# A change to a kernel

A Trainium2 kernel in raw Bass. Each change is traced through the code before it is run; then its result is given, and at the end why.

## The inputs

From the reference program:

~~~python
D_MODEL = 1024
BATCH = 1
SEQ = 512
DEPTH = 1
NSA_HEADS = 8
NSA_KV_GROUPS = 2
NSA_HPG = NSA_HEADS // NSA_KV_GROUPS
NSA_HEAD_DIM = 64
CMP_BLOCK = 32
CMP_STRIDE = 16
CMP_HIDDEN = 256
SLC_BLOCK = 64
SLC_COUNT = 16
WINDOW = 512
Q_BLOCK = 128
ROPE_THETA = 500000.0
ROPE_DIM = NSA_HEAD_DIM // 4
RET_HEADS = 4
RET_HEAD_DIM = 128
RET_CHUNK = 128
RET_ROT_BASE = 10000.0
MLP_HIDDEN = 4 * D_MODEL
NORM_EPS = 1e-6
NEG = -1e30
BIG = 1e30
NSA_Q_W = NSA_HEADS * NSA_HEAD_DIM
NSA_KV_W = NSA_KV_GROUPS * NSA_HEAD_DIM
RET_W = RET_HEADS * RET_HEAD_DIM
IN_SIZES = (NSA_Q_W, NSA_KV_W, NSA_KV_W, NSA_KV_W, NSA_KV_W, NSA_KV_W, NSA_KV_W, 3 * NSA_HEADS,
            RET_W, RET_W, RET_W, RET_W, D_MODEL, D_MODEL)
IN_WIDTH = sum(IN_SIZES)
DEPTH_2 = 2
N_A_LAYERS = DEPTH_2 // 2
N_B_LAYERS = DEPTH_2 - N_A_LAYERS
MLSTM_HEADS = 8
MLSTM_QK_DIM = D_MODEL // 2 // MLSTM_HEADS
MLSTM_V_DIM = D_MODEL // MLSTM_HEADS
MLSTM_CHUNK = 64
MLSTM_IN = sum(MLSTM_SPLITS)
D_FF = 2816
def setup_inputs(seed=0):
    out = dict(first_inputs(seed))
    for name, value in second_inputs(seed + 1).items():
        if name != "x":
            out[name + "_2"] = value
    return out
def setup_inputs(seed=0):
    import zlib
    import numpy as np
    out = dict(_drawn_inputs(seed))
    spreads = {}
    factors = {'cmp_pos_k': 8.0}
    for name, (base, spread) in spreads.items():
        noise = np.random.default_rng([zlib.crc32(name.encode()), seed]).standard_normal(out[name].shape)
        drawn = base * np.exp(spread * noise) if base else spread * noise
        out[name] = __import__('jax').numpy.asarray(drawn.astype(out[name].dtype))
    for name, factor in factors.items():
        out[name] = (out[name] * factor).astype(out[name].dtype)
    return out
~~~

## The kernel

This version passes the check below. Parts that the changes do not touch are left out, as marked.

~~~python
from contextlib import ExitStack
import numpy as np
import concourse.bass as bass
from concourse import mybir
F32, F32R = mybir.dt.float32, mybir.dt.float32r
BF16, I32 = mybir.dt.bfloat16, mybir.dt.int32
ACT = mybir.ActivationFunctionType
ALU = mybir.AluOpType
AX_X = mybir.AxisListType.X
P = 128
S = 512
D = 1024
KT = D // P
TT = S // P
# ... lines 15 to 18 left out
HD, HQ, KV = 64, 8, 2
RH, RD = 4, 128
CB, CS, CH = 32, 16, 256
# ... lines 22 to 27 left out
FH, FD = 16, 64
# ... lines 29 to 40 left out
        self.sem = sem
        self.n = 0
def shape_constants():
# ... lines 44 to 48 left out
    half, rot = 8, 16
# ... lines 50 to 67 left out
    at, off = {}, 0
    for k, v in c.items():
        at[k] = (off, off + v.shape[1])
# ... lines 71 to 96 left out
def packed_weights(inputs):
# ... lines 98 to 107 left out
    def rows(name, a, start, groups):
        half = a.shape[0] // 2
# ... lines 110 to 147 left out
def build(nc, io, at):
    top = ExitStack()
    with top:
# ... lines 151 to 199 left out
        def big_tiles(i, first=0, tiles=KT, dt=F32):
            src = big[i] if dt == F32 else big_halves[i]
            return src[:, first * S:(first + tiles) * S].rearrange("p (k s) -> p k s", s=S)
        bank = [top.enter_context(nc.psum_tensor(f"bank{i}", [P, 512], F32)) for i in range(8)]
# ... lines 204 to 210 left out
        products_done, evacuated = tally("products_done"), tally("evacuated")
# ... lines 212 to 221 left out
        positions_in, high_staged, den_ready = (tally(n) for n in ("positions_in", "high_staged", "den_ready"))
# ... lines 223 to 225 left out
        staged, scores_ready, max_ready, probs_ready = (tally(n) for n in ("staged", "scores_ready", "max_ready", "probs_ready"))
# ... lines 227 to 233 left out
        cmp_pe, cmp_dve, cmp_act, tables_dve, tables_act = (tally(n) for n in ("cmp_pe", "cmp_dve", "cmp_act", "tables_dve", "tables_act"))
        swapped, decays_in = [tally(f"swapped{n}") for n in range(5)], [tally(f"decays_in{r}") for r in range(2)]
        rotated, second_in = tally("rotated"), tally("second_in")
# ... lines 237 to 255 left out
        def load(eng, spec, b, slot, q):
            n = spec.forms[q][0] * spec.forms[q][1]
            src = spec.packed[b, :, 0:n] if isinstance(b, int) else spec.packed[bass.ds(b, 1), :, 0:n].rearrange("o p n -> (o p) n")
# ... lines 259 to 281 left out
        def hi_part(act, spec, nxt, b, q, m, half=None):
# ... lines 283 to 303 left out
        def lo_part(dve, spec, nxt, b, q, m, half=None):
# ... lines 305 to 324 left out
        def finish(spec):
# ... lines 326 to 362 left out
        def run(*stages):
            uses = {e for s in stages for e in s}
            with nc.Block(no_gpsimd_drain="gpsimd" not in uses) as block:
                if "sync" in uses:
                    @block.sync
                    def _(sp):
# ... lines 369 to 371 left out
                if "scalar" in uses:
                    @block.scalar
                    def _(act):
# ... lines 375 to 377 left out
                if "vector" in uses:
                    @block.vector
                    def _(dve):
# ... lines 381 to 383 left out
                if "gpsimd" in uses:
                    @block.gpsimd
                    def _(pool):
# ... lines 387 to 389 left out
                if "tensor" in uses:
                    @block.tensor
                    def _(pe):
# ... lines 393 to 397 left out
        def dense(name, chunks, early_dve=none, late_dve=none, early_act=none, late_act=none, tile_ready=None,
# ... lines 399 to 402 left out
            between = between or {}
# ... lines 404 to 531 left out
        def dense_rows(name, evac_dve=None, evac_act=None, late_dve=none, late_act=none, between=None, xs=None, tile_ready=None):
            spec, nxt, m = specs[name], after(name), marks()
            between = between or {}
            xs = xs or a_tiles
            tiles, width = spec.forms[0]
            def rows(fn):
# ... lines 538 to 543 left out
                            eng.wait_ge(rows_done.sem, m["rows"] + g * (TT - 1) + t + 1)
# ... lines 545 to 608 left out
        def high(act, k, vec, src=xT):
            act.activation(a_hi[:, k, :], src[:, k, :], ACT.Copy, scale=vec(k)).then_inc(split_hi_done.sem, 1)
        def low(dve, k, vec, b_hi, src=xT):
# ... lines 612 to 616 left out
        def split_gained(vec, src):
            b_hi, b_lo, b_pr = split_hi_done.n, split_lo_done.n, products_done.n
# ... lines 619 to 628 left out
        def pre_root():
            b_s, b_r, b_i, b_sp = sums_ready.n, root_ready.n, inv_ready.n, spread_ready.n
# ... lines 631 to 650 left out
        def add_and_split(vec, also=None):
            b_sq, b_sum, b_hi, b_lo, b_up, b_ho = squared.n, summed.n, split_hi_done.n, split_lo_done.n, updated.n, half_out.n
            each = 1 if also is None else 2
# ... lines 654 to 665 left out
                dve.wait_ge(halves_done.sem if last else products_done.sem, m["half"] + KT // 4 if last else m["prod"] + b + 1)
# ... lines 667 to 709 left out
        def rows_post(name, y, post, xs, ready, low_bank, add, pre, ahead_act=next_weights, ahead_dve=next_weights,
# ... lines 711 to 725 left out
            b_hi, b_lo, b_xt, b_xc, b_st = split_hi_done.n, split_lo_done.n, x_turned.n, x_copied.n, stored.n
# ... lines 727 to 907 left out
            def low_pair(dve, pair):
                for i, k in enumerate(order):
                    dve.wait_ge(split_hi_done.sem, b_hi + KT * pair + i + 1)
                    cols, half = slice((k % 2) * 2 * P, (k % 2 + 1) * 2 * P), slice(2 * P * pair, 2 * P * (pair + 1))
# ... lines 912 to 991 left out
        def first_tiles():
            for t in led:
                t.n = LEAD
            b_hi, b_lo, b_sq, b_sum = split_hi_done.n, split_lo_done.n, squared.n, summed.n
# ... lines 996 to 1107 left out
            return {"sync": sync, "gpsimd": gpsimd, "tensor": warm_up}, constants, dict(ahead_act=ahead_act, ahead_dve=ahead_dve, tile_ready=halves_ready(b_hi, b_lo),
                                                          between={(1, 7): end_of_first, (1, 11): in_second}, halved=True)
        def scaled_to(dst, scale=1.0):
            def early(dve, b, slot, m):
                dve.wait_ge(products_done.sem, m["prod"] + b + 1)
                for c in range(2):
                    out, src = dst[:, bass.ds(b * 2 + c, 1), :], bank[2 * slot + c][:, None, :]
# ... lines 1115 to 1118 left out
                ins.then_inc(evacuated.sem, 1)
            return early
        def copy_to(dst):
            def early(dve, b, slot, m):
# ... lines 1123 to 1125 left out
                ins.then_inc(evacuated.sem, 1)
            return early
        def add_to(dst):
            def early(dve, b, slot, m):
# ... lines 1130 to 1133 left out
                ins.then_inc(evacuated.sem, 1)
            return early
        def scaled_by(dst, scale):
            def early(dve, b, slot, m):
# ... lines 1138 to 1140 left out
                ins.then_inc(evacuated.sem, 1)
# ... lines 1142 to 1146 left out
        def rope_tables(work, pos_i, freq, cos, sin):
# ... lines 1148 to 1171 left out
            def act_part(act):
# ... lines 1173 to 1177 left out
                act.activation(sin[:, :], sin[:, :], ACT.Copy, scale=const[:, a0 + freq + 1:a0 + freq + 2]).then_inc(tables_act.sem, 1)
# ... lines 1179 to 1187 left out
        def attention(turns_n, q_of, k_of, v_of, static, space, factor, finish, together, lent, probs, free, key_bias=None, ends=None):
            GROUPS = (((0, 0), (1, P)), ((2, 0),), ((3, 0),))
            G, LAG, pairs = len(GROUPS), 3, 2 * turns_n
            groups = G * pairs
            probs_t = [lent[0:2], lent[2:4]]
            def turned_keys(p, e, j):
                return probs_t[p][e][:, j, j * P:S] if j < 3 else probs_t[p][e][:, 1, 0:P]
            score_bank, turn_bank, out_bank = bank[0:4], bank[4:6], (bank[7], bank[6])
            b_st, b_s, b_m, b_p, b_hi = staged.n, scores_ready.n, max_ready.n, probs_ready.n, high_staged.n
            b_n, b_t, b_c, b_o, b_d = weighted.n, probs_turned.n, probs_copied.n, out_ready.n, out_done.n
# ... lines 1198 to 1210 stand in the diff
                return 2 * (TT * (u // G) + sum(len(x) for x in GROUPS[:u % G]))
            def prob(u, e):
                return probs[2 * (u % 3) + e]
            def column(x, u, r, e):
# ... lines 1215 to 1218 left out
            def last_of(u):
                return u is not None and u % G == G - 1
            def tensor(pe):
                def score(u):
                    n = u // G
                    q, k = held[n]
                    out = [score_bank[2 * (u % 2) + e] for e in range(2)]
                    if u < 2:
                        pe.wait_ge(evacuated.sem, b_e - 1 + u)
                    if u % G == 0:
# ... lines 1229 to 1239 stand in the diff
                    for i, w, at in members(u):
                        for e in range(2):
                            last = pe.matmul(out[e][:, at + i * P:at + w], ident_b[:, :], bias_b[:, :], start=False, stop=(i, at) == GROUPS[u % G][-1])
                    last.then_inc(scores_ready.sem, 1)
                def turn(u):
                    if u == 0:
                        pe.wait_ge(rows_out.sem, b_ro)
                        pe.wait_ge(cmp_dve.sem, b_cd)
                    pe.wait_ge(weighted.sem, b_n + parts_until(u + 1))
                    for e in range(2):
                        if u >= 1:
                            pe.wait_ge(probs_copied.sem, b_c + 2 * u + e - 1)
                        for i, w, at in members(u):
                            for j in range(at, at + w, P):
                                last = pe.transpose(turn_bank[e][:, j:j + P], prob(u, e)[:, j:j + P], ident)
                        last.then_inc(probs_turned.sem, 1)
                def values(u):
# ... lines 1257 to 1262 left out
                    for j in range(TT):
                        for e in range(2):
                            rows = slice(64 * e, 64 * e + 64)
                            last = pe.matmul(out[rows, j * P:S], vals[:, j, rows], turned_keys(p, e, j),
# ... lines 1267 to 1269 left out
                def step(s, unit):
                    if unit(0) is not None:
                        score(unit(0))
                    if unit(LAG) is not None:
                        turn(unit(LAG))
                    if last_of(unit(LAG + 1)):
# ... lines 1276 to 1291 stand in the diff
                    if u >= 3:
                        dve.wait_ge(probs_ready.sem, b_p + parts_until(u - 2))
                    for e in range(2):
                        for r, (i, w, at) in enumerate(members(u)):
                            last = dve.tensor_reduce(column(neg_max, u, r, e), score_bank[2 * (u % 2) + e][:, at:at + w], AX_X, ALU.max,
                                                     negate=True)
                        last.then_inc(max_ready.sem, 1)
                def weigh(u):
                    n, count = u // G, 2 * len(members(u))
# ... lines 1301 to 1303 left out
                    for r, (i, w, at) in enumerate(members(u)):
                        for e in range(2):
                            x, scale = prob(u, e)[:, at:at + w], column(row_sum, u, r, e)
                            if factor is None:
# ... lines 1308 to 1311 left out
                def take(u):
                    n, p = u // G, u // G % 2
# ... lines 1314 to 1318 left out
                    finish(dve, n, out_bank[0 if together else p]).then_inc(out_done.sem, 1)
                def step(s, unit):
                    if unit(0) is not None:
                        maximum(unit(0))
                    if unit(1) is not None:
                        weigh(unit(1))
                    if last_of(unit(LAG + 2)):
                        take(unit(LAG + 2))
                    if s % G == 0 and unit(0) is not None and s // G + 1 < pairs:
# ... lines 1328 to 1344 stand in the diff
                    if u >= 3:
                        act.wait_ge(probs_turned.sem, b_t + 2 * u - 4)
                    for e in range(2):
                        act.wait_ge(max_ready.sem, b_m + 2 * u + e + 1)
                        for r, (i, w, at) in enumerate(members(u)):
                            act.activation(prob(u, e)[:, at:at + w], score_bank[2 * (u % 2) + e][:, at:at + w], ACT.Exp,
                                           bias=column(neg_max, u, r, e), accum_out=column(row_sum, u, r, e)).then_inc(probs_ready.sem, 1)
                def copy(u):
                    n, p = u // G, u // G % 2
                    if n >= 2:
                        act.wait_ge(out_ready.sem, b_o + n - 1)
                    for e in range(2):
                        act.wait_ge(probs_turned.sem, b_t + 2 * u + e + 1)
                        for i, w, at in members(u):
                            if i == 3:
                                act.activation(turned_keys(p, e, 3), turn_bank[e][:, 3 * P:4 * P], ACT.Copy)
                            m = min(i + 1, 3)
                            last = act.activation(probs_t[p][e][:, 0:m, i * P:(i + 1) * P],
                                                  turn_bank[e][:, at:at + m * P].rearrange("p (j t) -> p j t", t=P), ACT.Copy)
                        last.then_inc(probs_copied.sem, 1)
                def step(s, unit):
                    if s % G == 0 and unit(0) is not None and s // G + 1 < pairs:
                        stage_high(act, s // G + 1)
# ... lines 1368 to 1372 left out
            staged.n += staged_for(pairs - 1)
            high_staged.n += staged_for(pairs - 1)
            scores_ready.n += groups
            for t in (probs_ready, weighted):
                t.n += 2 * TT * pairs
            for t in (max_ready, probs_turned, probs_copied):
# ... lines 1379 to 1385 stand in the diff
                return x
            names = "abcd"[:len(shape)]
            return x.rearrange(f"p ({' '.join(names)}) -> p {' '.join(names)}", **dict(zip(names[1:], shape[1:])))
        def first_projections(o, vg, gate, tables, first_attention):
            qk, rqk = big_tiles(0), big_tiles(2)
            w1 = [big[1 + s][:, 0:KT * S].rearrange("p (j n) -> p j n", n=CH) for s in range(2)]
            pe_rows, w2, pe_t = region(2048, 2, P)[0:CB // 2], region(2304, 2, 2, HD), region(2560, 2, CB // 2)
            hid, hid_k, hid_v = region(2592, CH), region(2848, 2, KV, CB), region(2976, 2, KV, 4 * CB)
            v_blk, k_cmp, mx, coef = region(3488, KV, 4, HD), region(4000, CB), region(4032, KV, TT, 4), region(4064, KV, TT, 4)
            blk = big[3][:, 0:2048].rearrange("p (s j g c) -> p s j g c", s=2, j=CB // 2, g=KV)
            sc = big[3][:, 2048:3072].rearrange("p (g i h c) -> p g i h c", g=KV, i=TT, h=4)
            probs_t = big[3][:, 3072:4096].rearrange("p (g s) -> p g s", g=KV)
            work = [big_tiles(3)[:, n, :] for n in range(3)]
            cos, sin = (big_tiles(3)[:, n, :] for n in (4, 5))
# ... lines 1400 to 1407 left out
            def partners(pool, n, dst, src):
                for base in (0, 64):
                    for a, b in ((0, 8), (8, 0)):
                        pool.dma_start(dst[base + a:base + a + 8], src[base + b:base + b + 8]).then_inc(swapped[n].sem, 16)
            e_q = evacuated.n
            def swaps(pool):
                pool.wait_ge(pool_step.sem, b_pool + 3)
                pool.wait_ge(evacuated.sem, e_q + 2)
                partners(pool, 1, q_swapped[:, :, :], qk[:, 0:4, :])
                pool.wait_ge(tables_act.sem, 3)
                pool.memset(blk[:, :, :, :, NC:CB], 0.0).then_inc(pool_step.sem, 1)
                pool.wait_ge(evacuated.sem, e_q + 4)
                partners(pool, 2, k_swapped[:, 1:3, :], qk[:, 6:8, :])
            def first_swap(act, b, slot, m):
                if b == 0:
                    act.wait_ge(pool_step.sem, b_pool + 3)
                    act.wait_ge(evacuated.sem, e_q + 3)
                    partners(act, 0, k_swapped[:, 0:1, :], qk[:, 4:5, :])
            b_rot = rotated.n
# ... lines 1427 to 1430 left out
            def rotate_one(dve, n):
# ... lines 1432 to 1434 left out
                rotate(dve, x, y, cos, sin).then_inc(rotated.sem, 1)
            p0, d0, a0 = cmp_pe.n, cmp_dve.n, cmp_act.n
            b_in = [t.n for t in inputs_in]
            def positions_turned(pe):
# ... lines 1439 to 1441 left out
                last.then_inc(cmp_pe.sem, 1)
            def halves_swapped(pe):
                pe.wait_ge(evacuated.sem, e_q + 3)
                pe.wait_ge(rotated.sem, b_rot + 1)
                pe.matmul(bank[0][:, :], cst("swap_ret"), qk[:, 4, :], start=True, stop=True)
                pe.matmul(bank[1][:, :], cst("swap_ret"), qk[:, 5, :], start=True, stop=True).then_inc(cmp_pe.sem, 1)
            def hidden(pe):
                pe.wait_ge(evacuated.sem, e_q + 4)
                pe.wait_ge(pool_step.sem, b_pool + 4)
                lag = 6
                for n in range(CB // 2 + lag):
                    for s, j in ((0, n), (1, n - lag)):
                        if j == 0:
                            pe.wait_ge(inputs_in[1 + s].sem, b_in[1 + s] + 16)
                            pe.wait_ge(cmp_dve.sem, d0 + s + 1)
# ... lines 1457 to 1459 left out
                last.then_inc(cmp_pe.sem, 1)
            def hidden_turned(pe):
                pe.wait_ge(cmp_act.sem, a0 + 1)
                pe.wait_ge(rows_out.sem, b_rows)
                for t in range(2):
                    last = pe.transpose(bank[5][:, t * P:(t + 1) * P], hid[:, t * P:(t + 1) * P], ident)
                last.then_inc(cmp_pe.sem, 1)
            def keys(pe):
                pe.wait_ge(second_in.sem, 32)
                pe.wait_ge(cmp_act.sem, a0 + 2)
                for g in range(KV):
                    for t in range(2):
                        last = pe.matmul(bank[4][64 * g:64 * g + 64, 0:CB], w2[:, 0, t, :], hid_k[:, t, g, :], start=t == 0, stop=t == 1)
                last.then_inc(cmp_pe.sem, 1)
            def compressed_values(pe):
                pe.wait_ge(cmp_act.sem, a0 + 3)
                for g in range(KV):
# ... lines 1477 to 1492 stand in the diff
                    for i in range(TT):
                        last = pe.transpose(bank[5 + g][:, i * P:(i + 1) * P], sc[:, g, i, :, :].rearrange("p h c -> p (h c)"), ident)
                    last.then_inc(cmp_pe.sem, 1)
            def outputs(pe):
                pe.wait_ge(cmp_dve.sem, d0 + 10)
                for h in range(4):
                    for g in range(KV):
                        last = pe.matmul(bank[4 + h][64 * g:64 * g + 64, :], v_blk[:, g, h, :], probs_t[:, g, :], start=True, stop=True)
                    last.then_inc(cmp_pe.sem, 1)
            def blocks(dve):
                dve.wait_ge(pool_step.sem, b_pool + 4)
                dve.wait_ge(cmp_pe.sem, p0 + 2)
                for s in range(2):
                    for g in range(KV):
                        for h in range(2):
                            half = slice(64 * h, 64 * h + 64)
                            src = qk[half, 4 + s, :] if g == h else bank[s][half, :]
# ... lines 1510 to 1513 left out
                    last.then_inc(cmp_dve.sem, 1)
            def keys_values(dve):
                dve.wait_ge(cmp_pe.sem, p0 + 5)
                dve.tensor_copy(k_cmp[:, :], bank[4][:, 0:CB]).then_inc(cmp_dve.sem, 1)
                dve.wait_ge(cmp_pe.sem, p0 + 6)
# ... lines 1519 to 1521 left out
                last.then_inc(cmp_dve.sem, 1)
            def softmax(dve):
                bias = cst("cmp_bias").rearrange("p (i c) -> p i c", c=CB)[:, :, None, :].broadcast_to([P, TT, 4, CB])
                for g in range(KV):
                    dve.wait_ge(cmp_pe.sem, p0 + 8)
# ... lines 1527 to 1531 left out
                    dve.tensor_tensor(sc[:, g, :, :, :], sc[:, g, :, :, :], mx[:, g, :, :, None].broadcast_to([P, TT, 4, CB]),
                                      ALU.subtract).then_inc(cmp_dve.sem, 1)
                for g in range(KV):
# ... lines 1535 to 1543 left out
                    dve.tensor_tensor(sc[:, g, :, :, :], sc[:, g, :, :, :], coef[:, g, :, :, None].broadcast_to([P, TT, 4, CB]),
                                      ALU.mult).then_inc(cmp_dve.sem, 1)
            def probs_copied_dve(dve):
                for g in range(KV):
                    dve.wait_ge(cmp_pe.sem, p0 + 9 + g)
                    dve.tensor_copy(probs_t[:, g, :], bank[5 + g][:, :]).then_inc(cmp_dve.sem, 1)
            def outputs_copied(dve):
                for h in range(4):
                    dve.wait_ge(cmp_pe.sem, p0 + 11 + h)
                    last = dve.tensor_copy(o[:, h, :], bank[4 + h][:, :])
                last.then_inc(cmp_dve.sem, 1)
            def hidden_act(act):
                act.wait_ge(cmp_pe.sem, p0 + 3)
                act.activation(hid[:, :], bank[2][:, 0:CH], ACT.Silu).then_inc(cmp_act.sem, 1)
            def hidden_copies(act):
                act.wait_ge(cmp_pe.sem, p0 + 4)
                turned_hid = bank[5][:, 0:2 * P].rearrange("p (t s g c) -> p t s g c", t=2, s=2, c=CB)
                act.activation(hid_k[:, :, :, :], turned_hid[:, :, 0, :, :], ACT.Copy).then_inc(cmp_act.sem, 1)
# ... lines 1562 to 1564 left out
            def exponentials(act):
                for g in range(KV):
                    act.wait_ge(cmp_dve.sem, d0 + 5 + g)
# ... lines 1568 to 1591 left out
            def kcvc_late(dve, b, slot, m):
                if b == 0:
                    dve.wait_ge(cmp_pe.sem, p0 + 1)
                    dve.tensor_copy(pe_t[:, :, :], bank[6][:, 0:CB].rearrange("p (s j) -> p s j", s=2))
# ... lines 1596 to 1599 left out
            stages.append(dense("kcvc", two_chunks(a_tiles), scaled_to(qk[:, 4:8, :]), kcvc_late, none, first_swap,
                                ahead_dve=kcvc_ahead_dve, ahead_act=kcvc_ahead_act,
                                between={(0, 8): positions_turned}))
            stages.append({"sync": large_loads})
            def take_rows(dve, g, t):
                return dve.tensor_scalar(vg[:, t, :], bank[4 + t][:, 0:280], inv_col[:, t:t + 1], None, ALU.mult)
# ... lines 1606 to 1612 stand in the diff
                act.wait_ge(rows_out.sem, b_rows)
                act.activation(gate[:, :, :], vg[:, :, 256:280], ACT.Sigmoid)
            def ahead_dve(dve, second_block):
                second_block()
                keys_values(dve)
            def rqk_late_dve(dve, b, slot, m):
                if b == 0:
                    softmax(dve)
# ... lines 1621 to 1626 stand in the diff
            def rqk_late_act(act, b, slot, m):
# ... lines 1628 to 1643 stand in the diff
            def finish(dve, n, out):
# ... lines 1645 to 1651 stand in the diff
            qk = big_tiles(2)
            vg = big[3][:, 0:TT * 2 * RH * RD].rearrange("p (t g n) -> p t g n", t=TT, g=2)
            cat_hi, cat_lo = big_tiles(0, dt=F32R), big_tiles(1, dt=F32R)
            swapped_q, swapped_k = big_tiles(0, 4, 4), big_tiles(1, 4, 4)
            h = [qk[:, n, :].rearrange("p (t d) -> p t d", d=RD) for n in range(RH)]
            wts, decay = [region(2048 * e, TT, S) for e in range(2)], [region(4096 + S * e, S) for e in range(2)]
            b_att, b_done = out_ready.n, out_done.n
            b_rot = rotated.n
            b_hi, b_lo = split_hi_done.n, split_lo_done.n
            b_w0, b_table = weighted.n, tables_act.n
            def transfers(pool):
                pool.wait_ge(out_ready.sem, b_att)
                for n, dst, src in ((3, swapped_q, qk[:, 0:4, :]), (4, swapped_k, qk[:, 4:8, :])):
                    for a, b in ((0, 64), (64, 0)):
                        pool.dma_start(dst[a:a + 64], src[b:b + 64]).then_inc(swapped[n].sem, 16)
# ... lines 1667 to 1670 left out
            def split_act(act):
                act.wait_ge(out_done.sem, b_done)
                for k in range(4):
                    act.activation(cat_hi[:, k, :], o[:, k, :], ACT.Copy).then_inc(split_hi_done.sem, 1)
            def split_dve(dve):
                for k in range(4):
                    dve.wait_ge(split_hi_done.sem, b_hi + k + 1)
                    dve.tensor_tensor(cat_lo[:, k, :], o[:, k, :], cat_hi[:, k, :].bitcast(F32), ALU.subtract).then_inc(split_lo_done.sem, 1)
# ... lines 1679 to 1684 left out
            def rvg_late(dve, b, slot, m):
                if b < 2:
                    dve.wait_ge(tables_act.sem, b_table)
                    dve.wait_ge(swapped[3 + b].sem, 32)
                    rotate(dve, qk[:, 4 * b:4 * b + 4, :], (swapped_q, swapped_k)[b], *tables).then_inc(rotated.sem, 1)
            stages.append(dense_rows("rvg", evac_dve=rows_dve, late_dve=rvg_late,
                                     between={(0, 2): lambda pe: pe.wait_ge(out_done.sem, b_done)}))
            ssq, root = ret_ssq, ret_root
            b_s, b_w, b_o, b_od = scores_ready.n, weighted.n, out_ready.n, out_done.n
            b_hg, b_r, b_t, b_th, b_to, b_rows, b_a = head_gated.n, root_ready.n, turned.n, turned_hi.n, turned_out.n, rows_out.n, act_step.n
# ... lines 1695 to 1699 left out
            def scores(pe, n, tiles):
                if n == 0:
                    pe.wait_ge(rotated.sem, b_rot + 2)
                    pe.wait_ge(rows_out.sem, b_rows)
                pe.wait_ge(weighted.sem, b_w + TT * n)
                for j in tiles:
                    pe.matmul(score_tile(j), qk[:, 4 + n, j * P:(j + 1) * P], qk[:, n, j * P:S], start=True, stop=True).then_inc(scores_ready.sem, 1)
# ... lines 1707 to 1721 left out
            def weigh(dve, n, first, last):
# ... lines 1723 to 1725 left out
                for i in range(first, last):
                    j = score_order[i]
                    dve.wait_ge(scores_ready.sem, b_s + TT * n + {1: 3}.get(i, i + 1))
# ... lines 1729 to 1742 left out
            def low_turned(dve, n):
                dve.wait_ge(turned_hi.sem, b_th + n + 1)
                dve.tensor_tensor(cat_lo[:, 4 + n, :], turn_bank[n][:, :], cat_hi[:, 4 + n, :].bitcast(F32), ALU.subtract).then_inc(turned_out.sem, 1)
# ... lines 1746 to 1755 left out
            def high_turned(act, n):
                act.wait_ge(turned.sem, b_t + n + 1)
                act.activation(cat_hi[:, 4 + n, :], turn_bank[n][:, :], ACT.Copy).then_inc(turned_hi.sem, 1)
            b_gate = gated.n
            def gate_early(dve, b, slot, m):
# ... lines 1761 to 1763 left out
                ins.then_inc(evacuated.sem, 1)
            def sigmoid(act, b, m):
                act.wait_ge(evacuated.sem, m["evac"] + b + 1)
# ... lines 1767 to 1900 left out
        def mlp(rows, spare, h_hi, h_lo, b_sum, ready):
# ... lines 1902 to 1928 left out
                for g in range(4):
                    b_hid, b_part = hid_ready.n, part_ready.n
                    begin = {}
                    if g == 0:
                        begin = dict(tile_ready=ready, ahead_act=root_act, ahead_dve=root_dve,
                                     between={(0, "end"): total_mean(b_sum, KT), (1, 2): pe_root})
# ... lines 1935 to 1946 left out
                first = {"vector": lambda dve: dve.tensor_tensor(final_pre[:, :], gains[:, 2 * KT:3 * KT], gains[:, 3 * KT:4 * KT], ALU.mult)}
# ... lines 1948 to 1963 left out
        def both_roots(b_sum):
            b_s, b_r, b_i, b_sp = sums_ready.n, root_ready.n, inv_ready.n, spread_ready.n
# ... lines 1966 to 2003 left out
        def mlstm(ctx, b_sum, ready, rows, spare):
            y = big_tiles(2)
            qk = big_tiles(2)
# ... lines 2007 to 2031 left out
            b_a, b_d, b_p, b_st = act_step.n, dve_step.n, pe_step.n, rows_stored.n
# ... lines 2033 to 2088 left out
            b_s, b_w, b_o, b_od, b_n = scores_ready.n, weighted.n, out_ready.n, out_done.n, den_ready.n
# ... lines 2090 to 2112 left out
            def scores(pe, c, part):
                if part == 0 and c > 0:
                    pe.wait_ge(weighted.sem, b_w + PER * c)
                elif part == 1:
                    pe.wait_ge(weighted.sem, b_w + PER * c + 1)
                elif part == 2:
                    pe.wait_ge(weighted.sem, b_w + PER * c + 5)
                for e, j in (score_order[0:2], score_order[2:6], score_order[6:8])[part]:
                    half = slice(64 * e, 64 * e + 64)
                    pe.matmul(score_tile(e, j), qk[half, 4 + c, j * P:(j + 1) * P], qk[half, c, j * P:S],
                              start=True, stop=True).then_inc(scores_ready.sem, 1)
# ... lines 2124 to 2320 left out
                    act.wait_ge(rows_done.sem, m["rows"] + g * (TT - 1) + t + 1)
# ... lines 2322 to 2397 left out
        def ffn(l, begin, y, u, z, free):
# ... lines 2399 to 2407 left out
                for g, (f0, n) in enumerate(FG):
# ... lines 2409 to 2433 left out
                            dve.wait_ge(halves_done.sem, m["half"] + ((b + 1) // 2 if isinstance(b, int) else m["i"] + 1))
# ... lines 2435 to 2440 left out
                    def late_dve(dve, b, slot, m, tap=tap):
                        dve.wait_ge(first_out.sem, m["first"] + b + 1)
                        for c in range(2):
                            if c == 1:
                                dve.wait_ge(evacuated.sem, m["evac"] + b + 1)
# ... lines 2446 to 2455 left out
                        dve.tensor_tensor(h_lo[:, bass.ds(b, 1), :], z[slot][:, 0:1, :], h_hi[:, bass.ds(b, 1), :].bitcast(F32),
                                          ALU.subtract).then_inc(hid_ready.sem, 1)
# ... lines 2458 to 2474 left out
        def fox(y, begin, small):
                gT = y
                with ExitStack() as inner:
                    kT, qT = big_tiles(1), big_tiles(2)
                    v = big[3][:, 0:TT * FH * FD].rearrange("p (t n) -> p t n", t=TT)
                    with ExitStack() as tmp:
# ... lines 2481 to 2488 left out
                        def f_rows(dve, b, slot, m):
                            dve.wait_ge(products_done.sem, m["prod"] + b + 1)
                            dve.tensor_copy(lf[:, :], bank[2 * slot][0:FH, :]).then_inc(evacuated.sem, 1)
# ... lines 2492 to 2507 left out
                        def gate_sums(dve, b, slot, m):
# ... lines 2509 to 2515 left out
                            else:
                                rows = slice(32 * (b - 1), 32 * (b - 1) + FH)
# ... lines 2518 to 2524 left out
                        def gate_logs(act, b, slot, m):
# ... lines 2526 to 2528 left out
                            else:
                                rows = slice(32 * (b - 1), 32 * (b - 1) + FH)
# ... lines 2531 to 2538 left out
                        def gates_act(act, b, slot, m):
# ... lines 2540 to 2542 left out
                            ins.then_inc(evacuated.sem, 1)
# ... lines 2544 to 2546 left out
                def space(n):
# ... lines 2548 to 2550 left out
                def finish(dve, n, out):
# ... lines 2552 to 2556 left out
                b_hi, b_lo, b_done = split_hi_done.n, split_lo_done.n, out_done.n
                def split_high(act):
                    for k in range(KT):
                        act.wait_ge(out_done.sem, b_done + k + 1)
                        act.activation(a_hi[:, k, :], gT[:, k, :], ACT.Copy).then_inc(split_hi_done.sem, 1)
                def split_low(dve, tiles):
# ... lines 2563 to 2569 stand in the diff
                def begins(begin):
                    return lambda eng, b, slot, m: begin(eng) if b == 2 else None
                stages.append(dense("fq", two_chunks(a_tiles), scaled_by(qT, float(FD) ** -0.5), begins(begin_dve), none, begins(begin_act)))
                stages += [attend, {"scalar": split_high, "vector": lambda dve: split_low(dve, [KT - 1])}]
                split_hi_done.n += KT
                split_lo_done.n += KT
                more, begin = rows_post("fout", y, 1, a_tiles, halves_ready(b_hi, b_lo), 0, False, lambda k: gain(8, k))
                b_out = out_ready.n
                return stages + more, begin, lambda pool: pool.wait_ge(out_ready.sem, b_out)
        y = big_tiles(0)
# ... lines 2580 to 2586 left out
        rows = [x[:, 0:2 * S].rearrange("p (c s) -> p c s", s=S) for x in flat]
# ... lines 2588 to 2606 left out
def kernel(**inputs):
# ... lines 2608 to 2610 left out
    packed, at, decay = shape_constants()
# ... lines 2612 to 2633 left out
~~~

## The check

Each version is built for the chip and then run in the instruction-level simulator with its race detector on. The run must end, and the outputs must be finite and agree with the reference within bounds. A version can fail by a data race, a semaphore race, a deadlock, NaN or inf, wrong values, a read of memory that it has not written, or a refusal by the build. The simulator fills memory that was never written with NaN and refuses most reads of bytes that still belong to an earlier tile. The race detector takes semaphore waits and drains, with what follows from them, as order. Queue order serves between TensorE's matmuls and transposes, except in the row-tile case below; on another engine it does not order a compute instruction's write after an earlier compute instruction's read, whatever the distance. It also counts as data races, when nothing orders them, two engines on one PSUM bank and 32-partition quadrant, reads included; two matmuls from different row tiles of one tiling mode into one bank and quadrant; and two Pool instructions in which different Q7 cores both read or both write the same 16 partitions, the cores being counted from each operand's start partition. A wait on an engine's compute instruction covers its earlier compute instructions. Most reads of SBUF or PSUM bytes last written under another tensor's name are refused, padding included.

## Change 1, to the kernel above

~~~diff
--- before.py
+++ after.py
@@ -1198,13 +1198,10 @@
             b_e, b_ro, b_cd = free
             heads = [slice(64 * e, 64 * e + 64) for e in range(2)]
             held = [space(n) for n in range(pairs)]
-            once = 2 if static else 0
-            each = 1 if static else 2
             def staged_for(n):
-                return once + each * (n + 1)
-            def stagings(n):
-                q, k = held[n]
-                return [(q, q_of(n))] + ([] if static else [(k, k_of(n))])
+                return 4 + n // 2 * 2 if static else 2 * (n + 1)
+            def query_half(n):
+                return [(n // 2 + 1, n % 2)] if n // 2 + 1 < turns_n else []
             def members(u):
                 return [(i, (i + 1) * P, at) for i, at in GROUPS[u % G]]
             def parts_until(u):
@@ -1229,11 +1226,17 @@
                         pe.wait_ge(staged.sem, b_st + staged_for(n))
                     if u >= 2:
                         pe.wait_ge(probs_ready.sem, b_p + parts_until(u - 1))
-                    for a, b in ((0, 0), (0, 1), (1, 0)):
+                    if static:
                         for i, w, at in members(u):
                             for e in range(2):
-                                pe.matmul(out[e][:, at:at + w], q[a][heads[e], i * P:(i + 1) * P], k[b][heads[e], 0:w],
-                                          start=a == 0 and b == 0 and at == 0, stop=False)
+                                for b in range(2):
+                                    pe.matmul(out[e][:, at:at + w], q[e][:, i * P:(i + 1) * P], k[e][b][:, 0:w], start=b == 0 and at == 0, stop=False)
+                    else:
+                        for a, b in ((0, 0), (0, 1), (1, 0)):
+                            for i, w, at in members(u):
+                                for e in range(2):
+                                    pe.matmul(out[e][:, at:at + w], q[a][heads[e], i * P:(i + 1) * P], k[b][heads[e], 0:w],
+                                              start=a == 0 and b == 0 and at == 0, stop=False)
                     if key_bias is not None:
                         for i, w, at in members(u):
                             key_bias(pe, [x[:, at:at + w] for x in out], n, w)
@@ -1276,16 +1279,32 @@
                         values(unit(LAG + 1))
                 steps(LAG + 2, step)
             def stage_low(dve, n):
-                for r, (st, src) in enumerate(stagings(n)):
-                    dve.wait_ge(high_staged.sem, b_hi + once + n * each + r + 1)
+                if static:
+                    for t, e in query_half(n - 1):
+                        query_low(dve, t, e)
+                    return
+                q, k = held[n]
+                for r, (st, src) in enumerate(((q, q_of(n)), (k, k_of(n)))):
+                    dve.wait_ge(high_staged.sem, b_hi + 2 * n + r + 1)
                     dve.tensor_tensor(st[1], src, st[0].bitcast(F32), ALU.subtract).then_inc(staged.sem, 1)
+            def query_low(dve, t, e):
+                q, src = held[2 * t][0], q_of(2 * t)
+                dve.wait_ge(high_staged.sem, b_hi + 2 * t + e + 3)
+                dve.tensor_tensor(q[e][heads[1 - e], :], src[heads[e], :], q[e][heads[e], :].bitcast(F32), ALU.subtract).then_inc(staged.sem, 1)
+            def keys_low(dve):
+                for p in range(2):
+                    k, src = held[p][1], k_of(p)
+                    dve.wait_ge(high_staged.sem, b_hi + p + 1)
+                    for e in range(2):
+                        for rows in heads:
+                            last = dve.tensor_tensor(k[e][1][rows, :], src[heads[e], :], k[e][0][heads[e], :].bitcast(F32), ALU.subtract)
+                    last.then_inc(staged.sem, 1)
             def begin_dve(dve):
                 if static:
-                    for p in range(2):
-                        k = held[p][1]
-                        dve.wait_ge(high_staged.sem, b_hi + p + 1)
-                        dve.tensor_tensor(k[1], k_of(p), k[0].bitcast(F32), ALU.subtract).then_inc(staged.sem, 1)
-                stage_low(dve, 0)
+                    query_low(dve, 0, 0)
+                    query_low(dve, 0, 1)
+                else:
+                    stage_low(dve, 0)
             def vector(dve):
                 def maximum(u):
                     dve.wait_ge(scores_ready.sem, b_s + u + 1)
@@ -1328,17 +1347,36 @@
                         stage_low(dve, s // G + 1)
                 steps(LAG + 3, step)
             def stage_high(act, n):
+                if static:
+                    for t, e in query_half(n - 1):
+                        if t == 1:
+                            act.wait_ge(staged.sem, b_st + 2)
+                        else:
+                            act.wait_ge(scores_ready.sem, b_s + G * (2 * t - 2))
+                        query_high(act, t, e)
+                    return
                 if n == 1:
                     act.wait_ge(evacuated.sem, b_e)
                 elif n >= 2:
                     act.wait_ge(scores_ready.sem, b_s + G * (n - 1))
-                for st, src in stagings(n):
+                q, k = held[n]
+                for st, src in ((q, q_of(n)), (k, k_of(n))):
                     act.activation(st[0], src, ACT.Copy).then_inc(high_staged.sem, 1)
+            def query_high(act, t, e):
+                act.activation(held[2 * t][0][e][heads[e], :], q_of(2 * t)[heads[e], :], ACT.Copy).then_inc(high_staged.sem, 1)
+            def keys_high(act):
+                for p in range(2):
+                    k, src = held[p][1], k_of(p)
+                    for e in range(2):
+                        for rows in heads:
+                            last = act.activation(k[e][0][rows, :], src[heads[e], :], ACT.Copy)
+                    last.then_inc(high_staged.sem, 1)
             def begin_act(act):
                 if static:
-                    for p in range(2):
-                        act.activation(held[p][1][0], k_of(p), ACT.Copy).then_inc(high_staged.sem, 1)
-                stage_high(act, 0)
+                    query_high(act, 0, 0)
+                    query_high(act, 0, 1)
+                else:
+                    stage_high(act, 0)
                 act.activation(warm[:, :], one[:, :], ACT.Exp)
             def scalar(act):
                 def exponential(u):
@@ -1379,7 +1417,7 @@
                 t.n += 2 * groups
             out_ready.n += pairs
             out_done.n += turns_n if together else pairs
-            return {"tensor": tensor, "vector": vector, "scalar": scalar}, begin_act, begin_dve
+            return {"tensor": tensor, "vector": vector, "scalar": scalar}, begin_act, begin_dve, keys_high, keys_low
         def region(off, *shape):
             x = shared[:, off:off + int(np.prod(shape))]
             if len(shape) == 1:
@@ -1477,16 +1515,18 @@
                     for t in range(2):
                         last = pe.matmul(bank[6][:, g * HD:(g + 1) * HD], hid_v[:, t, g, :], w2[:, 1, t, :], start=t == 0, stop=t == 1)
                 last.then_inc(cmp_pe.sem, 1)
-            def scores(pe):
-                pe.wait_ge(cmp_dve.sem, d0 + 3)
-                pe.wait_ge(rotated.sem, b_rot + 2)
-                for n in range(4 * TT):
-                    for g in range(KV):
-                        i, h, half = n // 4, n % 4, slice(64 * g, 64 * g + 64)
-                        last = pe.matmul(bank[(7, 4)[g]][:, n * CB:(n + 1) * CB], qk[half, h, i * P:(i + 1) * P], k_cmp[half, :],
-                                         start=True, stop=True)
-                        if n == 4 * TT - 1:
-                            last.then_inc(cmp_pe.sem, 1)
+            def scores(i):
+                def of_row_tile(pe):
+                    pe.wait_ge(cmp_dve.sem, d0 + 3)
+                    pe.wait_ge(rotated.sem, b_rot + 2)
+                    for h in range(4):
+                        for g in range(KV):
+                            n, half = 4 * i + h, slice(64 * g, 64 * g + 64)
+                            last = pe.matmul(bank[(7, 4)[g]][:, n * CB:(n + 1) * CB], qk[half, h, i * P:(i + 1) * P], k_cmp[half, :],
+                                             start=True, stop=True)
+                            if n == 4 * TT - 1:
+                                last.then_inc(cmp_pe.sem, 1)
+                return of_row_tile
             def probs_turned_pe(pe):
                 for g in range(KV):
                     pe.wait_ge(cmp_dve.sem, d0 + 7 + g)
@@ -1606,7 +1646,7 @@
             stages.append(dense_rows("vg", evac_dve=take_rows, late_dve=lambda dve, b, slot, m: rotate_one(dve, 1 + b),
                                      late_act=lambda act, b, slot, m: hidden_act(act) if b == 0 else None, between={(0, 0): halves_swapped, (0, TT - 1): hidden}))
             b_rows = rows_out.n
-            attention_stage, begin_exp, begin_dve = first_attention((evacuated.n + 4, b_rows, cmp_dve.n))
+            attention_stage, begin_exp, begin_dve, keys_high, keys_low = first_attention((evacuated.n + 4, b_rows, cmp_dve.n))
             def ahead_act(act, second_block):
                 second_block()
                 hidden_copies(act)
@@ -1621,6 +1661,7 @@
                 elif b == 1:
                     probs_copied_dve(dve)
                     table2_dve(dve)
+                    keys_low(dve)
                 elif b == 2:
                     outputs_copied(dve)
                     begin_dve(dve)
@@ -1628,16 +1669,18 @@
                 if b == 0:
                     exponentials(act)
                 elif b == 1:
+                    keys_high(act)
                     table2_act(act)
                 elif b == 2:
                     begin_exp(act)
             stages.append(dense("rqk", two_chunks(a_tiles), scaled_to(rqk), rqk_late_dve, none, rqk_late_act, ahead_act=ahead_act, ahead_dve=ahead_dve,
-                                between={(0, 2): hidden_turned, (0, 6): keys, (0, 10): compressed_values, (1, 1): scores,
+                                between={(0, 2): hidden_turned, (0, 6): keys, (0, 10): compressed_values,
+                                         (0, 12): scores(0), (0, 14): scores(1), (1, 0): scores(2), (1, 2): scores(3),
                                          (2, 1): probs_turned_pe, (2, 8): outputs}))
             return stages + [attention_stage]
         def nsa(o, vg, gate, free):
             qk = big_tiles(0)
-            space = [big_tiles(1, 4 * r, 4, F32R) for r in range(2)]
+            k_held, q_held = big_tiles(1, dt=F32R), big_tiles(0, 4, 4, F32R)
             def factor(n, e, i):
                 col = 3 * (n // 2) + 12 * e + n % 2 + 1
                 return gate[:, i, col:col + 1]
@@ -1645,7 +1688,8 @@
                 dst = o[:, n // 2, :]
                 return dve.tensor_tensor(dst, out[:, :], dst, ALU.add)
             return attention(HQ // 2, lambda n: qk[:, n // 2, :], lambda n: qk[:, 6 + n % 2, :], lambda n: vg[:, :, n % 2 * P:n % 2 * P + P], True,
-                             lambda n: [[x[:, r + n % 2, :] for x in space] for r in (0, 2)], factor, finish, True,
+                             lambda n: [[q_held[:, 2 * (n // 2 % 2) + e, :] for e in range(2)],
+                                        [[k_held[:, 4 * (n % 2) + 2 * e + r, :] for r in range(2)] for e in range(2)]], factor, finish, True,
                              [big_tiles(3, 3 * e, 3) for e in range(2)] + [region(2048 + 1536 * e, 3, S) for e in range(2)],
                              sq + y_part + [big_tiles(3)[:, r, :] for r in (6, 7)], free)
         def retention(o, tables, sigs):
@@ -2563,7 +2607,7 @@
                     for k in tiles:
                         dve.wait_ge(split_hi_done.sem, b_hi + k + 1)
                         dve.tensor_tensor(a_lo[:, k, :], gT[:, k, :], a_hi[:, k, :].bitcast(F32), ALU.subtract).then_inc(split_lo_done.sem, 1)
-                attend, begin_act, begin_dve = attention(
+                attend, begin_act, begin_dve, _, _ = attention(
                     FH // 4, lambda n: qT[:, n, :], lambda n: kT[:, n, :], lambda n: v[:, :, n * P:(n + 1) * P], False, space, None, finish, False,
                     fx_probs_t, sq + y_part + [a_plain[:, r, :] for r in (4, 5)], (evacuated.n + 4, rows_out.n, cmp_dve.n), key_bias,
                     lambda dve: split_low(dve, range(KT - 1)))
~~~

### Trace

1. The diff, in order.
- `staged_for`, `query_half`: new counts for `staged` and `high_staged` when `static`; the other form becomes `2 * (n + 1)`.
- `score`: static form multiplies full 128-row `q[e]` by `k[e][b]` into `score_bank`; the split form moves to `else`.
- `stage_low`, `query_low`, `keys_low`, `begin_dve`: DVE writes of low parts; waits on `high_staged`, increments `staged`.
- `stage_high`, `query_high`, `keys_high`, `begin_act`: ACT writes of high parts.
- The return becomes five values; the two callers unpack five.
- The compressed `scores` becomes `scores(i)`, placed at (0,12), (0,14), (1,0), (1,2); banks 7 and 4.
- rqk block 1 gains `keys_high` (ACT) and `keys_low` (DVE).
- `nsa`: `k_held` is all of big[1]; `q_held` is tiles 4 to 7 of big[0].

2. Counts. `attention(HQ // 2, ...)` gives turns_n = 4, pairs = 8, groups 24. ACT order on `high_staged`: keys p=0, p=1 give 1, 2; queries (0,0), (0,1) give 3, 4; then (1,0) 5, up to (3,1) 10. `query_low` waits `b_hi + 2 * t + e + 3`: 3 for (0,0), 6 for (1,1), 10 for (3,1). These match. DVE increments `staged` twice in `keys_low` and once per query half, so also 10. `staged_for(7)` = 4 + 6 = 10, which is the final tally on both. PE asks for 4 at n=0 and 1, 6 at n=2, 8 at n=4, 10 at n=6: keys plus the query tiles up to n//2. No mismatch.

3. Trips. Staging runs at s = 0, 3, ... 18 with n = s//3 + 1 from 1 to 7. `query_half(n - 1)`: n=1 gives (1,0), n=2 (1,1), n=3 (2,0), n=4 (2,1), n=5 (3,0), n=6 (3,1), n=7 nothing since 4 < 4 fails. Tile t=1 is whole after s=3 and first used at u=6; t=2 after s=9, used at u=12; t=3 after s=15, used at u=18. ACT waits for t=2 on `scores_ready` b_s + 6, reached once u=5 is scored; the first such wait stands at s=6. For t=3 it is b_s + 12 at s=12. Neither needs the data it is about to stage, so no cycle forms.

4. Is `q_held` overwriting live tiles? Its tiles 0 and 1 are qk tiles 4 and 5, its tiles 2 and 3 are qk tiles 6 and 7, the sources of `k_of`. Turn 1 takes `2 * (n // 2 % 2) + e` = 2 + e, so it writes the key tiles. ACT first does `act.wait_ge(staged.sem, b_st + 2)`, which both passes of `keys_low` must meet, and each waited for `keys_high`. So DVE's reads and ACT's own earlier reads are both complete. `query_low(1, e)` writes the other half of the same tile after `high_staged` 5 or 6, which follows that wait.

5. Tiles 4 and 5 for t=0 were read by `blocks` (DVE) and `halves_swapped` (PE). ACT at block 0 ran `exponentials`, which waits `cmp_dve` d0+5; `blocks` gave d0+1 and d0+2 earlier on DVE, after waiting p0+2 from `halves_swapped`. So `query_high(0, e)` is ordered after both. DVE's `query_low(0, e)` inherits that order through `high_staged`, so its write after its own read is covered too.

6. Turn 2 reuses tiles 4 and 5 after b_s + 6, and turn 3 reuses tiles 6 and 7 after b_s + 12: the scores of pairs 0, 1 and 2, 3. Each group's increment is on its last matmul, and the Trainium skill's tensor engine page states that matmuls complete in program order. DVE's half follows through ACT. The reuse closes.

7. Keys into big[1]. `w1[0]` lived there and `hidden` read it; ACT waited p0+3 in `hidden_act`, so `keys_high` is later. DVE's `keys_low` waits for `keys_high`. The source tiles 6 and 7 must be rotated: `rotate_one(dve, 1 + b)` sits in the vg stage on DVE, before `softmax` raises d0+5, which ACT awaited. Does `table2_act` or `table2_dve` use big[1] as scratch? Those lines are left out; the printed `work` is in big[3]. Nothing printed puts scratch in big[1], so this stays a residual risk.

8. Are all read rows written? `q[e]` has rows `heads[e]` from ACT and `heads[1 - e]` from DVE. `k[e][0]` and `k[e][1]` each get both halves by `for rows in heads`. All writes and PE reads use the F32R view, so the names agree. The product is (hi, lo)·(hi, hi) for b=0 and (hi, lo)·(lo, lo) for b=1, all four terms of head e. The values are right, with lo·lo added.

9. Operand legality. Outputs may start at partition 64 with inputs at 0, or the reverse. Both DVE inputs start on `heads[e]`, so the two-input quadrant hazard does not arise. The Trainium skill's vector engine page models input and output start quadrants separately, so a shifted output is an ordinary instruction.

10. PSUM bits in the static score. For group 0, `start` is true only at b=0, at=0 and clears the whole bank; b=1 then adds. Member 1 at column 128 starts with clear bits, overwrites at b=0 and adds at b=1. Each e has its own bank, and K is now 128, so no row tiles meet. Closed by `start=b == 0 and at == 0`.

11. Compressed scores moved into block 0. Bank 4 still held keys in columns 0:32; `pe.wait_ge(cmp_dve.sem, d0 + 3)` follows the DVE copy to `k_cmp`. g=0 goes to bank 7 and g=1 to bank 4, so the row tiles stay apart, and rqk uses banks 0 to 3. Only n=15, in `scores(3)`, increments, twice: p0+7 and p0+8, after p0+6 as before.

12. Can PE at (0,12) wait for ever on d0+3? `keys_values` runs in `ahead_dve` and needs p0+5 from (0,6). PE already waits at (0,10) for a0+3 from `ahead_act`, so ahead work on ACT precedes block 0's end. The same place for DVE lies in left-out lines of `dense`, but the parallel argument makes it likely. Whether steps 12 and 14 exist is also left out; two chunks of KT = 8 suggest 16 steps, and (1, 11) is used elsewhere.

13. Block 1 order: ACT does `keys_high` with no wait, then `table2_act`; DVE does `table2_dve`, then `keys_low`. ACT never waits on `keys_low` there, so no cycle. Dropping `evacuated` b_e from static staging is harmless: the writes are in big[0], while PE keeps its own bank wait.

14. After attention, `transfers` overwrites tiles 4 to 7 of big[0] and big[1] only after `out_ready` b_att, which covers every score read. The fox path keeps 2(n+1) and 2n+r+1, as the old formula gave with once=0, each=2.

15. No fault is found. The riskiest new access is turn 1 overwriting the key tiles, closed by `act.wait_ge(staged.sem, b_st + 2)`. What remains is the unseen table scratch and the place of `ahead_dve`. The forecast is that the version passes.

Verdict before the run: it passes the check (chance of passing: 80 in 100).

### Result

The version passed the check.

## Why change 1 passed

A near version deadlocked:

~~~text
DeadlockException: Deadlock detected!
simulate(): machine quiescent with 9 timeline(s) still parked — deadlock:
  Core 0: PE waits for DVE, DVE waits for PE.
  The program has branches, so an instruction said to be still to come may never run.
  Core 0: PE is stuck at I-7564 (EventSemaphore, just before kernel.py:1233): staged (Sem155) is 37 and must be >= 38. DVE I-3396 (TensorTensor, kernel.py:1293) would add 1, but comes 9 instructions after I-3385, where DVE is stuck; 20 more instructions would add to it.
[cut]
~~~

From that version to this one:

~~~diff
--- before.py
+++ after.py
@@ -1200,5 +1200,5 @@
             held = [space(n) for n in range(pairs)]
             def staged_for(n):
-                return 4 + 2 * n if static else 2 * (n + 1)
+                return 4 + n // 2 * 2 if static else 2 * (n + 1)
             def query_half(n):
                 return [(n // 2 + 1, n % 2)] if n // 2 + 1 < turns_n else []
~~~

The tightest place is the count PE waits for before it scores a pair: `return 4 + n // 2 * 2 if static else 2 * (n + 1)`. Query tiles now serve two pairs, and their halves are staged one per pair, a turn ahead. `staged` reaches b_st+4 before attention, b_st+5 at s=0 and b_st+6 at s=3. Pair 1 (u=3) therefore asks for only 4, and pair 2 (u=6) asks for 6, already made at s=3.

The near version had `4 + 2 * n`, so pair 1 asked for 6. DVE's step runs `maximum(unit(0))` before `stage_low(dve, s // G + 1)`. At s=3, `maximum(3)` waits for the scores of u=3, which PE withholds until the sixth increment, and that increment comes from `query_low(1, 1)` later in the same DVE step.

The message agrees: `staged` is 37 and must be 38, so b_st = 32 and 37 = 32+5. The pending TensorTensor I-3396 comes 9 instructions after I-3385, where DVE is stuck, likely the wait in `maximum(3)`. The rule comes from the code's order, confirmed by the message: a wait may not need an increment that stands behind its own consumer.

The trace in hindsight. The forecast was right. Steps 2 and 3 decided it: PE's counts 4, 4, 6, 8, 10 against tile 1 "whole after s=3 and first used at u=6". They did not spell out that DVE runs `maximum` before `stage_low`, the order that makes the margin matter; step 15 named the key-tile overwrite instead, sound but not where the near version broke.

Step 11 is false in "Compressed scores moved into block 0": only `scores(0)` and `scores(1)` are there; `scores(2)` and `scores(3)` stand at (1, 0) and (1, 2). Its semaphore counts hold.

Step 12 guessed at `dense` and `ahead_dve`, and step 7 left the table scratch open. The pass settles these for the simulator's check; on the chip, not run.

To carry over. When staged operands become shared by several consumers, recompute the wait count for each consumer, and check that the increment it needs is issued before the producing engine's own wait on that consumer's result.
